# A change to a kernel

A Trainium2 kernel in Tile for eight cores. Each change is traced through the code before it is run; then its result is given, and at the end why.

## The inputs

From the reference program:

~~~python
D_MODEL = 1024
BATCH = 1
SEQ = 512
DEPTH = 1
PLE_DIM = 256
D_MIX = D_MODEL
CONV_CH = D_MIX // 2
CONV_GROUPS = 8
CONV_WIDTH = 31
ATTN_WIDTH = D_MIX - CONV_CH
HEAD_DIM = 64
N_HEADS = ATTN_WIDTH // HEAD_DIM
ROT_DIM = HEAD_DIM // 4
ROPE_THETA = 500000.0
MOBA_BLOCK = 256
MOBA_TOPK = 3
Q_CHUNK = 16
N_GROUPS = 4
EXPERTS_PER_GROUP = 8
N_EXPERTS = N_GROUPS * EXPERTS_PER_GROUP
TOPK_IN_GROUP = 2
D_EXPERT = D_MODEL // 4
IN_COLS = 2 * CONV_CH + 3 * ATTN_WIDTH
EPS = 1e-6
kernel_name = 'hymba_conformer_moba_hmoe_block'
_drawn_inputs = setup_float32
def setup_float32(seed: int = 0) -> dict:
    key = jax.random.key(0)
    ks = jax.random.split(key, 24)
    f32 = jnp.float32
    nrm = lambda k, shape, s: jax.random.normal(k, shape, f32) * s
    L = DEPTH
    return {
        'x': nrm(ks[0], (BATCH, SEQ, D_MODEL), 1.0),
        'p': nrm(ks[1], (DEPTH, BATCH, SEQ, PLE_DIM), 1.0),
        'g_mix': 1.0 + nrm(ks[2], (L, D_MODEL), 0.02),
        'w_in': nrm(ks[3], (L, D_MODEL, IN_COLS), D_MODEL ** -0.5),
        'w_dw': nrm(ks[4], (L, CONV_WIDTH, CONV_CH), CONV_WIDTH ** -0.5),
        'b_dw': nrm(ks[5], (L, CONV_CH), 0.02),
        'conv_ln_g': 1.0 + nrm(ks[6], (L, CONV_CH), 0.02),
        'conv_ln_b': nrm(ks[7], (L, CONV_CH), 0.02),
        'beta_conv': 1.0 + nrm(ks[8], (L, CONV_CH), 0.02),
        'beta_attn': 1.0 + nrm(ks[9], (L, ATTN_WIDTH), 0.02),
        'w_out': nrm(ks[10], (L, D_MIX, D_MODEL), D_MIX ** -0.5),
        'g_ffn': 1.0 + nrm(ks[11], (L, D_MODEL), 0.02),
        'w_group': nrm(ks[12], (L, D_MODEL, N_GROUPS), D_MODEL ** -0.5),
        'b_group': nrm(ks[13], (L, N_GROUPS), 0.01),
        'w_erouter': nrm(ks[14], (L, N_GROUPS, D_MODEL, EXPERTS_PER_GROUP), D_MODEL ** -0.5),
        'b_erouter': nrm(ks[15], (L, N_GROUPS, EXPERTS_PER_GROUP), 0.01),
        'w_gate': nrm(ks[16], (L, N_EXPERTS, D_MODEL, D_EXPERT), D_MODEL ** -0.5),
        'w_up': nrm(ks[17], (L, N_EXPERTS, D_MODEL, D_EXPERT), D_MODEL ** -0.5),
        'w_down': nrm(ks[18], (L, N_EXPERTS, D_EXPERT, D_MODEL), D_EXPERT ** -0.5),
        'g_ple': 1.0 + nrm(ks[19], (L, D_MODEL), 0.02),
        'w_ple_gate': nrm(ks[20], (L, D_MODEL, D_MODEL), D_MODEL ** -0.5),
        'b_ple_gate': nrm(ks[21], (L, D_MODEL), 0.02),
        'w_ple_proj': nrm(ks[22], (L, PLE_DIM, D_MODEL), PLE_DIM ** -0.5),
        'g_final': 1.0 + nrm(ks[23], (D_MODEL,), 0.02),
    }
def setup_float32(seed=0):
    import zlib
    import numpy as np
    out = dict(_drawn_inputs(seed))
    spreads = {}
    factors = {'conv_ln_g': 10.525,
     'conv_ln_b': 11.102,
     'beta_conv': 11.3,
     'beta_attn': 10.546,
     'b_group': 31.334,
     'b_erouter': 34.079,
     'g_ple': 64.0,
     'b_ple_gate': 64.0,
     'g_final': 8.495,
     'g_ffn': 4.983}
    for name, (base, spread) in spreads.items():
        noise = np.random.default_rng([zlib.crc32(name.encode()), seed]).standard_normal(out[name].shape)
        drawn = base * np.exp(spread * noise) if base else spread * noise
        out[name] = __import__('jax').numpy.asarray(drawn.astype(out[name].dtype))
    for name, factor in factors.items():
        out[name] = (out[name] * factor).astype(out[name].dtype)
    return out
def setup_inputs():
    return {k: jnp.asarray(v).astype(jnp.bfloat16) for k, v in setup_float32(0).items()}
~~~

## The kernel

This version passes the check below. Parts that the changes do not touch are left out, as marked.

~~~python
import numpy as np
import concourse.bass as bass
from concourse import mybir
F32 = mybir.dt.float32
BF = mybir.dt.bfloat16
H16 = mybir.dt.float16
ALU = mybir.AluOpType
AF = mybir.ActivationFunctionType
AX = mybir.AxisListType
PE_T, ACT_T, DVE_T = mybir.EngineType.PE, mybir.EngineType.Activation, mybir.EngineType.DVE
CORES = ("core_a", "core_b", "hbm")
def input_shard_spec():
    return {
        "p": (None, None, CORES, None),
        "w_dw": (None, None, CORES),
        "b_dw": (None, CORES),
    }
def _rope_tables():
    pos = np.arange(512, dtype=np.float32)
    inv = np.power(np.float32(500000.0), -np.arange(0, 16, 2, dtype=np.float32) / 16)
    ang = pos[:, None] * inv[None, :]
    c, s = np.cos(ang).T, np.sin(ang).T
    C = np.ones((80, 512), np.float32)
    S = np.zeros((80, 512), np.float32)
    for b in (0, 64):
        C[b:b + 8] = c
        C[b + 8:b + 16] = c
        S[b:b + 8] = -s
        S[b + 8:b + 16] = s
    C[0:64] *= 0.125
    S[0:64] *= 0.125
    return np.stack([C, S], 1).astype(np.float16)
def kernel(tc, ins, outs):
    nc = tc.nc
    from contextlib import ExitStack
    with ExitStack() as es:
        sb = es.enter_context(tc.sbuf_pool(name="sb", bufs=1))
        tm = es.enter_context(tc.sbuf_pool(name="tm", bufs=8))
        with tc.manual_schedule():
# ... lines 40 to 46 stand in the diff
        for n in [n for n in pools if n in ("bank", "dbl", "sgl")][::-1]:
            pools.pop(n).release()
        for n, b in bufs.items():
            pools[n] = tc.alloc_tile_pool(name=n, bufs=b, space=bass.MemoryType.PSUM, reuse_waits="tile")
    psum(bank=8)
    def T(shape, dt, name, **k):
        if name in TMP:
            return tm.tile(shape, dt, name=name, tag="t")
        if name in EARLY:
            if "ea" not in pools:
                pools["ea"] = tc.alloc_tile_pool(name="ea", bufs=1)
            return pools["ea"].tile(shape, dt, name=name, **k)
        if name in LATE:
            if "la" not in pools:
                pools["ea"].release()
                pools["la"] = tc.alloc_tile_pool(name="la", bufs=1, reuse_waits="tile")
            return pools["la"].tile(shape, dt, name=name, **k)
        return sb.tile(shape, dt, name=name, **k)
    def P(shape=(128, 512), dt=F32, name="bank"):
        pool = pools["bank"] if "bank" in pools else pools["sgl"]
        return pool.tile(list(shape), dt, name=name, tag="bank")
    def D():
        return pools["dbl"].tile([128, 4, 256], F32, name="dbl", tag="dbl")
    V, S, G, PE, SY = nc.vector, nc.scalar, nc.gpsimd, nc.tensor, nc.sync
    out = outs[0]
    yr = T([128, 4, 64], H16, "yr")
    ar = T([128, 4, 64], H16, "ar")
# ... lines 74 to 82 stand in the diff
def _main(tc, nc, ins, out, T, P, D, psum, V, S, G, PE, SY, cc, yr, ar, hr, ge, er, fr):
    sems = cc.sems
    x = ins["x"][0]
    xa = T([128, 4, 1024], BF, "xa")
    xv = x.rearrange("(t p) d -> p t d", p=128)
    for t in range(4):
        SY.dma_start(out=xa[:, t, :], in_=xv[:, t, :])
    prB = T([32, 64], BF, "prB")
    S.dma_start(out=prB[0:31, :], in_=ins["w_dw"][0])
    S.dma_start(out=prB[31:32, :], in_=ins["b_dw"][:, :])
    pcol = T([128, 5, 8], BF, "pcol")
    def pload(i, n, eng=SY):
        src = ins[n][0] if len(ins[n].shape) == 2 else ins[n][:]
        eng.dma_start(out=pcol[:, i, :], in_=src.rearrange("(p k) -> p k", k=8))
    pload(0, "g_mix", S)
    pid = nc.sync.partition_id()
    wi = T([128, 8, 5, 64], BF, "wi")
    wv = ins["w_in"][0].rearrange("(p k) (c n) -> p k c n", k=8, c=5)
    for c in (0, 1, 2, 3, 4):
        SY.dma_start(out=wi[:, :, c, :], in_=wv[:, :, c, bass.ds(pid * 64, 64)])
    tab = T([80, 2, 512], H16, "tab")
    SY.dma_start(out=tab[:], in_=nc.inline_tensor(_rope_tables(), "rope")[:, :, :])
    ccol = T([128, 4, 4], BF, "ccol")
    for i, n in enumerate(("conv_ln_g", "conv_ln_b", "beta_conv", "beta_attn")):
        SY.dma_start(out=ccol[:, i, :], in_=ins[n][0].rearrange("(p a) -> p a", a=4))
    xo = T([64, 1024], BF, "xo")
    SY.dma_start(out=xo[:], in_=x[bass.ds(pid * 64, 64), :])
    po = T([64, 256], BF, "po")
    SY.dma_start(out=po[:], in_=ins["p"][0, 0])
    wo = T([128, 8, 1024], BF, "wo")
    wov = ins["w_out"][0].rearrange("(h p a) d -> h p a d", h=2, a=4)
    SY.dma_start(out=wo[:, 0:4], in_=wov[0])
    wr = T([128, 4, 8, 8], BF, "wr")
    SY.dma_start(out=wr[:], in_=ins["w_erouter"][0].rearrange("g (p k) e -> p g k e", k=8))
    wrg = T([128, 8, 4], BF, "wrg")
    SY.dma_start(out=wrg[:], in_=ins["w_group"][0].rearrange("(p k) g -> p k g", k=8))
    for i, n in ((1, "g_ffn"), (2, "g_ple"), (3, "g_final"), (4, "b_ple_gate")):
        pload(i, n)
    brow = T([1, 36], BF, "brow")
    SY.dma_start(out=brow[:, 0:4], in_=ins["b_group"][:, :])
    SY.dma_start(out=brow[:, 4:36], in_=ins["b_erouter"][:, :, :].rearrange("o g e -> o (g e)"))
    wg = T([128, 4, 8, 256], BF, "wg")
    wu = T([128, 4, 8, 256], BF, "wu")
    wd = T([128, 4, 2, 1024], BF, "wd")
    wpg = T([128, 8, 1024], BF, "wpg")
    wpp = T([128, 2, 1024], BF, "wpp")
    def load_e(dst, n, es):
        k = dst.shape[2]
        for e in es:
            w = ins[n][0, bass.ds(pid + 8 * e, 1)]
            SY.dma_start(out=dst[:, e], in_=w.rearrange("o (p k) n -> p (o k) n" if k == 8 else "o (k p) n -> p (o k) n", k=k))
# ... lines 134 to 139 stand in the diff
                    pattern=[[-1, 128]], channel_multiplier=1)
    wz = T([128, 512], BF, "wz")
    V.memset(wz[:], 0.0)
    onesf = T([128, 128], F32, "onesf")
    V.memset(onesf[:], 1.0)
    onesb = T([128, 1], BF, "onesb")
    V.memset(onesb[:], 1.0)
    mhalf = T([128, 4], F32, "mhalf")
    V.memset(mhalf[:], -0.5)
    scr1 = T([128, 1], F32, "scr1")
    G.tensor_tensor(scr1[:], onesf[:, 0:1], mhalf[:, 0:1], op=ALU.pow)
    idb = T([128, 128], BF, "idb")
    V.tensor_copy(idb[:], ident[:])
    idh = T([128, 128], H16, "idh")
    V.tensor_copy(idh[:], ident[:])
    perm = T([128, 80], H16, "perm")
    V.memset(perm[:], 0.0)
    for b in (0, 64):
        V.tensor_copy(perm[:, b:b + 8], idh[:, b + 8:b + 16])
        V.tensor_copy(perm[:, b + 8:b + 16], idh[:, b:b + 8])
    cmask = T([128, 128], BF, "cmask")
    G.memset(cmask[:], 0.0)
    G.affine_select(out=cmask[:], in_=cmask[:], compare_op=ALU.is_ge, fill=-1e30, base=0,
                    pattern=[[-1, 128]], channel_multiplier=1)
    U2 = T([128, 286], H16, "U2")
    V.memset(U2[0:64, 0:30], 0.0)
    scr2 = T([128, 1], F32, "scr2")
    S.activation(scr2[:], mhalf[:, 0:1], AF.Exp)
    def warm(n, w=512):
        b = P()
        for _ in range(n):
            PE.matmul(b[:, 0:w], wz[:, 0:128], wz[:, 0:w], start=True, stop=True)
    warm(5)
    wdw = T([128, 32], F32, "wdw")
    pB_ps = P([64, 32], BF)
    PE.transpose(pB_ps[:], prB[:], idb[0:32, 0:32])
    V.tensor_copy(wdw[0:64], pB_ps[:])
    S.copy(wdw[64:128], pB_ps[:])
    warm(6)
    dg = T([128, 31, 128], H16, "dg")
    def diag(j, eng):
        eng.tensor_scalar(dg[:, j, :], (ident if eng is G else idh)[:], wdw[:, j:j + 1], 0.5, op0=ALU.mult, op1=ALU.mult)
    gmf = T([128, 8], F32, "gmf")
    V.tensor_copy(gmf[:], pcol[:, 0, :])
    for j in range(0, 4):
        diag(j, G)
# ... lines 186 to 193 left out
    def sq_act(t, c0, c1, col):
        S.activation(junk[0][:, c0:c1], xa[:, t, c0:c1], AF.Square, scale=1.0 / 32, accum_out=ssq[:, col:col + 1])
    def sq_dve(t, c0, c1, col):
        V.scalar_tensor_tensor(junk[1][:, c0:c1], xa[:, t, c0:c1], 1.0 / 1024, xa[:, t, c0:c1], op0=ALU.mult, op1=ALU.mult, accum_out=ssq[:, col:col + 1])
    def norm_pow(t):
        if t == 3:
            G.tensor_scalar(ssq[:, t:t + 1], ssq[:, t:t + 1], ssq[:, 4:5], 1e-6, op0=ALU.add, op1=ALU.add)
        else:
            G.tensor_scalar(ssq[:, t:t + 1], ssq[:, t:t + 1], 1e-6, None, op0=ALU.add)
        G.tensor_tensor(rstd[:, t:t + 1], ssq[:, t:t + 1], mhalf[:, 0:1], op=ALU.pow)
    def norm_d(t):
        drs[t] = T([128, 128], H16, f"dr{t}")
        V.tensor_scalar(drs[t][:], idh[:], rstd[:, t:t + 1], None, op0=ALU.mult)
    tps = {}
    def norm_tr(t):
        xk = xa[:, t, :].rearrange("p (m k) -> p k m", k=8)
        for h in range(2):
            tp = P([128, 4, 128])
            for k in range(4):
                PE.matmul(tp[:, k, :], xk[:, h * 4 + k, :], drs[t][:], start=True, stop=True)
            tps[t, h] = tp
    def norm_e(t, h, eng):
        cs = slice(t * 128, (t + 1) * 128)
        tp = tps[t, h]
        if eng is V:
            V.tensor_tensor(hT[:, 4 * h:4 * h + 4, cs], tp[:], pcol[:, 0, 4 * h:4 * h + 4].unsqueeze(2).to_broadcast([128, 4, 128]), op=ALU.mult)
        else:
            for k in range(4):
                S.activation(hT[:, 4 * h + k, cs], tp[:, k, :], AF.Copy, scale=gmf[:, 4 * h + k:4 * h + k + 1])
# ... lines 223 to 249 left out
    for j in range(4, 16):
        diag(j, G)
# ... lines 252 to 256 left out
    p_ag = P()
# ... lines 258 to 260 left out
    S.activation(th[:], p_ag[64:128], AF.Tanh, scale=0.5)
    p_qk = P()
    proj(p_qk, 128, 256, 0, 512)
    V.scalar_tensor_tensor(U2[0:64, 30:286], th[:, 0:256], 1.0, p_ag[0:64, 0:256], op0=ALU.add, op1=ALU.mult)
    V.scalar_tensor_tensor(U2[64:128, 0:286], th[:, 226:512], 1.0, p_ag[0:64, 226:512], op0=ALU.add, op1=ALU.mult)
    qkr = T([128, 512], H16, "qkr")
    S.copy(qkr[:], p_qk[:])
# ... lines 268 to 271 left out
    p_v = P([128, 4, 64])
# ... lines 273 to 276 left out
    S.copy(vt[:], p_v[:])
    S.copy(kT[:], qkr[64:128])
    V.tensor_tensor(t1[:], qkr[0:80], tab[:, 0, :], op=ALU.mult)
    p_y = P([128, 256])
    p_rt = P([80, 512])
# ... lines 282 to 285 left out
    V.tensor_tensor(t2[:], p_rt[:], tab[:, 1, :], op=ALU.mult)
    V.tensor_tensor(kT[0:16], t1[64:80], t2[64:80], op=ALU.add)
    V.tensor_tensor(qT[:], t1[0:64], t2[0:64], op=ALU.add)
    ys = T([64, 512], H16, "ys")
    S.activation(ys[:, 0:256], p_y[0:64], AF.Identity, bias=wdw[0:64, 31:32])
    S.activation(ys[:, 256:512], p_y[64:128], AF.Identity, bias=wdw[64:128, 31:32])
    cc.remote_dma_broadcast_einops(yr[:], ys[:].rearrange_multi_partition("(b a) t -> b a t", a=4), remote_sem=sems[0], rearrange="R b a (S f) -> S (R b) a f")
    onesh = T([128, 128], H16, "onesh")
    V.memset(onesh[:], 1.0 / 512)
    iota = T([128, 256], H16, "iota")
    G.iota(iota[:], pattern=[[1, 256]], base=1, channel_multiplier=0, allow_small_or_imprecise_dtypes=True)
    ltri = T([128, 128], BF, "ltri")
    G.memset(ltri[:], 1.0)
    G.affine_select(out=ltri[:], in_=ltri[:], compare_op=ALU.is_gt, fill=0.0, base=0,
                    pattern=[[1, 128]], channel_multiplier=-1)
    wrf = T([128, 8, 36], F32, "wrf")
    G.tensor_tensor(wrf[:, :, 0:4], wrg[:], pcol[:, 1, :].unsqueeze(2).to_broadcast([128, 8, 4]), op=ALU.mult)
    for g in range(4):
        G.tensor_tensor(wrf[:, :, 4 + 8 * g:12 + 8 * g], wr[:, g], pcol[:, 1, :].unsqueeze(2).to_broadcast([128, 8, 8]), op=ALU.mult)
    bf_ = T([1, 36], F32, "bf_")
    G.tensor_copy(bf_[:], brow[:])
    bsel = T([128, 16], BF, "bsel")
    onesq = T([128, 128], BF, "onesq")
    G.memset(onesq[:], 1.0)
# ... lines 310 to 313 left out
    for i in (3, 2, 1, 0):
        W = (i + 1) * 128
        s = P()
        PE.matmul(s[:, 0:W], qT[:, i * 128:W], kT[:, 0:W], start=True, stop=False)
        PE.matmul(s[:, i * 128:W], idb[:], cmask[:], start=False, stop=True)
        sps[i] = s
    def a_max(i):
        W = (i + 1) * 128
        V.tensor_reduce(nm[:, i:i + 1], sps[i][:, 0:W], axis=AX.X, op=ALU.max, negate=True)
    def a_exp(i):
        W = (i + 1) * 128
        prs[i] = T([128, W], H16, f"pr{i}")
        S.activation(prs[i][:], sps[i][:, 0:W], AF.Exp, bias=nm[:, i:i + 1], accum_out=rs[:, i:i + 1])
    def a_rec(i):
        V.reciprocal(rs[:, i:i + 1], rs[:, i:i + 1])
        dns[i] = T([128, 128], H16, f"dr{i}")
        V.tensor_scalar(dns[i][:], idh[:], rs[:, i:i + 1], None, op0=ALU.mult)
    def a_tr(i, act):
        tp = P([128, 4, 128])
        for j in range(i + 1):
            PE.matmul(tp[:, j, :], prs[i][:, j * 128:(j + 1) * 128], dns[i][:], start=True, stop=True)
        dst = PT[:, 0:i + 1, i * 128:(i + 1) * 128]
        if act:
            S.copy(dst, tp[:, 0:i + 1, :])
        else:
            V.tensor_copy(dst, tp[:, 0:i + 1, :])
    def bcn(t, n):
        return t.unsqueeze(1).to_broadcast([t.shape[0], n, 64])
    def stat(sq, n, dst_ps, ones):
        for r in range(n):
            PE.matmul(dst_ps, sq[:, r, :], ones, start=(r == 0), stop=(r == n - 1))
    def rpow(pp, n, eps, name):
        m = T([64, 1], F32, name + "m")
        V.tensor_scalar(m[:], pp, 1.0 / n, eps, op0=ALU.mult, op1=ALU.add)
        r = T([64, 1], F32, name + "r")
        G.tensor_tensor(r[:], m[:], mhalf[0:64, 0:1], op=ALU.pow)
        return r
    def bcast(r, K, name):
        d = T([64, 64], F32, name + "d")
        V.tensor_scalar(d[:], ident[0:64, 0:64], r[:], None, op0=ALU.mult)
        b = P([K, 64])
        PE.matmul(b[:], onesf[0:64, 0:K], d[:], start=True, stop=True)
# ... lines 356 to 361 stand in the diff
    a_max(1)
    a_rec(3)
    a_exp(2)
    a_max(0)
    a_exp(1)
    a_exp(0)
    xoT = T([128, 8, 64], F32, "xoT")
    xok = xo[:].rearrange("p (m k) -> p k m", k=8)
# ... lines 370 to 405 stand in the diff
    V.scalar_tensor_tensor(cu[:], tz[:], 1.0, z[:], op0=ALU.add, op1=ALU.mult)
    csq = T([128, 4, 64], BF, "csq")
# ... lines 408 to 413 stand in the diff
    def wout(h, d0, d1, p_x):
        for d in range(d0, d1):
            for r in range(4):
# ... lines 417 to 435 stand in the diff
    for k in range(2):
        PE.transpose(tpp[:, k, :], po[:, k * 128:(k + 1) * 128], idb[0:64, 0:64])
    PE.matmul(p_b[:], onesf[0:1, 0:64], bf_[:], start=True, stop=True)
# ... lines 439 to 458 stand in the diff
    S.activation(sq2[:], x2[:], AF.Square)
# ... lines 460 to 470 stand in the diff
    tp2 = [P([64, 4, 128], BF) for _ in range(2)]
    for k in range(8):
        PE.transpose(tp2[k // 4][:, k % 4, :], x2g[:, k, :], idb[:])
    def h2_out(h):
        S.activation(h2[h][:], tp2[h][:], AF.Copy, scale=r2[:])
    def h2_send(h):
        cc.remote_dma_broadcast_einops(hr[h][:], h2[h][:].rearrange("p k f -> p (k f)").rearrange_multi_partition("(b a) f -> b a f", a=4), remote_sem=sems[2 if h == 0 else 9], repeat="R b a f -> S (R b) a f")
    h2_out(0)
    h2_send(0)
    lg = T([64, 36], F32, "lg")
    V.scalar_tensor_tensor(lg[:], p_l[:], r2[:], bb[:], op0=ALU.mult, op1=ALU.add)
    gneg = T([64, 1], F32, "gneg")
    V.tensor_reduce(gneg[:], lg[:, 0:4], axis=AX.X, op=ALU.max, negate=True)
    gex = T([64, 4], F32, "gex")
    gsum = T([64, 1], F32, "gsum")
    S.activation(gex[:], lg[:, 0:4], AF.Exp, bias=gneg[:], accum_out=gsum[:])
    h2_out(1)
    gm = T([64, 4], F32, "gm")
    V.tensor_scalar(gm[:], lg[:, 0:4], gneg[:], 0.0, op0=ALU.add, op1=ALU.is_lt)
    em = T([64, 4, 8], F32, "em")
    V.scalar_tensor_tensor(em[:], gm[:].unsqueeze(2).to_broadcast([64, 4, 8]), -1e30,
                           lg[:, 4:36].rearrange("p (g e) -> p g e", g=4), op0=ALU.mult, op1=ALU.add)
    emf = em[:].rearrange("p g e -> p (g e)")
    top = T([64, 8], F32, "top")
    V.max(top[:], emf)
    nt = T([64, 1], F32, "nt")
    V.tensor_scalar(nt[:], top[:, 0:1], -1.0, None, op0=ALU.mult)
    ex = T([64, 32], F32, "ex")
    S.activation(ex[:], emf, AF.Exp, bias=nt[:])
    den = T([64, 1], F32, "den")
    V.scalar_tensor_tensor(ex[:], emf, top[:, 1:2], ex[:], op0=ALU.is_ge, op1=ALU.mult, accum_out=den[:])
    V.tensor_tensor(den[:], den[:], gsum[:], op=ALU.mult)
    V.reciprocal(den[:], den[:])
    gt = T([64, 8, 4], H16, "gt")
# ... lines 505 to 510 stand in the diff
    V.tensor_scalar(mk[:], ge[:], 0.0, None, op0=ALU.is_gt)
# ... lines 512 to 519 stand in the diff
    for a in range(4):
        PE.matmul(prank[:], ltri[:], mk[:, a, :].unsqueeze(1).to_broadcast([128, 4, 4]), start=(a == 0), stop=False)
    for a in range(3):
        PE.matmul(prank[:, a + 1:4, :], idb[:], mk[:, a, :].unsqueeze(1).to_broadcast([128, 3 - a, 4]), start=False, stop=(a == 2))
    pcnt = P([128, 8])
    PE.matmul(pcnt[:], onesq[:], wz[:, 0:8], start=True, stop=False)
    PE.matmul(pcnt[:, 0:4], onesq[:], msum[:], start=False, stop=False)
    for e in range(3):
        PE.matmul(pcnt[:, 5 + e:8], onesq[:], msum[:, e:e + 1].to_broadcast([128, 3 - e]), start=False, stop=(e == 2))
    rank = T([128, 4, 4], F32, "rank")
    V.scalar_tensor_tensor(rank[:], prank[:], 1.0, mk[:], op0=ALU.add, op1=ALU.mult)
    cnt = T([1, 8], mybir.dt.int32, "cnt")
    V.tensor_scalar(cnt[:, 0:4], pcnt[0:1, 0:4], 1.0, float(CAP), op0=ALU.max, op1=ALU.min)
    V.tensor_scalar(cnt[:, 4:8], pcnt[0:1, 4:8], float(SLOTS), None, op0=ALU.min)
    pcnt_s = T([128, 8], F32, "pcnt_s")
    V.tensor_copy(pcnt_s[:], pcnt[:])
    why = "the counts are clamped to this range on DVE"
    n_pe = nc.values_load_multi_w_load_instructions(cnt[0:1, 0:4], engines=[PE_T], min_val=1, max_val=CAP, skip_runtime_bounds_check_because=why)[1]
    n_ev = nc.values_load_multi_w_load_instructions(cnt[0:1, 0:4], engines=[ACT_T], min_val=1, max_val=CAP, skip_runtime_bounds_check_because=why)[1]
    o_ev = nc.values_load_multi_w_load_instructions(cnt[0:1, 4:8], engines=[DVE_T], min_val=0, max_val=SLOTS, skip_runtime_bounds_check_because=why)[1]
    def shp(eng, r, step, num, n):
        eng.move_shape([eng.shape_register(r)], [[(step, num), (1, n)]])
    se = [T([128, 4, CAP], BF, f"se{i}") for i in range(4)]
    def mk_sel(e):
        for a in range(4):
            V.tensor_scalar(se[e][:, a, :], iota[:, 0:CAP], rank[:, a, e:e + 1], None, op0=ALU.is_equal)
    mk_sel(0)
# ... lines 547 to 566 stand in the diff
        b = D()
        for k in range(4):
            for a in range(4):
                PE.matmul(sreg(b[:, k, 0:CAP], PE, e), hr[h][:, a, k * 128:(k + 1) * 128], sreg(se[e][:, a, :], PE, e), start=(a == 0), stop=(a == 3))
        S.activation(sreg(hg[e % 2][:, 4 * h:4 * h + 4, 0:CAP], S, e), sreg(b[:, :, 0:CAP], S, e), AF.Copy)
    def expert(e):
        b = D()
        for m in range(4):
            w = wg if m < 2 else wu
            for k in range(8):
                PE.matmul(sreg(b[:, m, 0:CAP], PE, e), w[:, e, k, (m % 2) * 128:(m % 2 + 1) * 128], sreg(hg[e % 2][:, k, 0:CAP], PE, e), start=(k == 0), stop=(k == 7))
        t, g, h = tg[e % 2], gu[e % 2], hd[e % 2]
        shp(S, 4, 256, 2, n_ev[e])
        S.activation(sreg(t[:, :, 0:CAP], S, 4), sreg(b[:, 0:2, 0:CAP], S, 4), AF.Tanh, scale=0.5)
        S.activation(sreg(g[:, :, 0:CAP], S, e), sreg(b[:, :, 0:CAP], S, e), AF.Copy)
        V.scalar_tensor_tensor(t[:, :, 0:CAP], t[:, :, 0:CAP], 1.0, g[:, 0:2, 0:CAP], op0=ALU.add, op1=ALU.mult)
        V.tensor_tensor(h[:, :, 0:CAP], t[:, :, 0:CAP], g[:, 2:4, 0:CAP], op=ALU.mult)
    def down(e):
        h_ = hd[e % 2]
        for h in range(2):
            b = D()
            for c in range(4):
                d = 4 * h + c
                for m in range(2):
                    PE.matmul(sreg(b[:, c, 0:CAP], PE, e), wd[:, e, m, d * 128:(d + 1) * 128], sreg(h_[:, m, 0:CAP], PE, e), start=(m == 0), stop=(m == 1))
            S.activation(sreg(yt[:, 4 * h:4 * h + 4, 0:CAP], S, e), sreg(b[:, :, 0:CAP], S, e), AF.Copy, scale=0.5)
        V.tensor_copy(yT[:, :, bass.ds(o_ev[e], CAP)], yt[:, :, 0:CAP])
    cc.wait_inc(sems[2], 16, acquire=[hr[0][:]])
    gather(0, 0)
    mk_sel(1)
    gather(1, 0)
    cc.wait_inc(sems[9], 16, acquire=[hr[1][:]])
# ... lines 599 to 602 left out
    expert(0)
    ocol = T([128, 4], F32, "ocol")
    V.tensor_copy(ocol[:], pcnt_s[:, 4:8])
    pk = T([128, 4, 4], F32, "pk")
    V.tensor_tensor(pk[:], mk[:], ocol[:].unsqueeze(1).to_broadcast([128, 4, 4]), op=ALU.mult)
    V.tensor_tensor(pk[:], pk[:], rank[:], op=ALU.add)
    pos = T([128, 4], F32, "pos")
    V.tensor_reduce(pos[:], pk[:], axis=AX.X, op=ALU.add)
    gtok = T([128, 4], F32, "gtok")
    V.tensor_reduce(gtok[:], ge[:], axis=AX.X, op=ALU.add)
    seg = T([128, 4, SLOTS], BF, "seg")
    for a in range(4):
        V.tensor_scalar(seg[:, a, :], iota[:], pos[:, a:a + 1], gtok[:, a:a + 1], op0=ALU.is_equal, op1=ALU.mult)
    gather(2, 0)
    gather(2, 1)
    expert(1)
    down(0)
    gather(3, 0)
    gather(3, 1)
    expert(2)
    down(1)
    sT = T([128, 2, 4, 128], BF, "sT")
    def sel_t(src, s_):
        b = P([128, 4, 128], BF)
        for a in range(4):
            PE.transpose(b[:, a, :], src[:, a, s_ * 128:(s_ + 1) * 128], idb[:])
        V.tensor_copy(sT[:, s_], b[:])
    sel_t(seg, 0)
    expert(3)
    down(2)
    sel_t(seg, 1)
# ... lines 634 to 639 stand in the diff
            PE.transpose(b[:, d, :], yT[:, d, s_ * 128:(s_ + 1) * 128], idb[:])
        if s_:
            V.tensor_copy(yb[:, s_, :], b[:].rearrange("p a b -> p (a b)"))
        else:
            S.copy(yb[:, s_, :], b[:].rearrange("p a b -> p (a b)"))
    for a in range(4):
        for h in range(2):
            b = P()
            for r in range(2):
                PE.matmul(b[:], sT[:, r, a, :], yb[:, r, h * 512:(h + 1) * 512], start=(r == 0), stop=(r == 1 and h == 0))
            if h:
                PE.matmul(b[:], idb[:], ysds[a][:, 512:1024], start=False, stop=True)
                S.copy(ysds[a][:, 512:1024], b[:])
            else:
                V.tensor_tensor(ysds[a][:, 0:512], b[:], ysds[a][:, 0:512], op=ALU.add)
        cc.remote_dma_broadcast_einops(er[a][:], ysds[a][:].rearrange_multi_partition("(S b) f -> S b f", S=8), remote_sem=sems[4 + a], rearrange="R S b f -> S (R b) f")
    p_pp = P([128, 8, 64])
    for d in range(8):
        for k in range(2):
# ... lines 659 to 664 stand in the diff
        cc.wait_inc(sems[4 + a], 16, acquire=[er[a][:]])
        for k in range(8):
# ... lines 667 to 711 stand in the diff
~~~

## The check

Each version is built for the chip and then run in the instruction-level simulator with its race detector on. The run must end, and the outputs must be finite and agree with the reference within bounds. A version can fail by a data race, a semaphore race, a deadlock, NaN or inf, wrong values, a read of memory that it has not written, or a refusal by the build. The simulator fills memory that was never written with NaN and refuses most reads of bytes that still belong to an earlier tile. Tile gives a tile its slot at its first write; tiles of one tag take their slots in the order in which the code first writes them, while other ready work may be reordered; a deadlock over slots is found when the kernel is built.

## Change 1, to the kernel above

~~~diff
--- before.py
+++ after.py
@@ -40,7 +40,7 @@
             _body(tc, nc, ins, outs, sb, tm)
 TMP = {"t1", "t2", "th", "yc", "ysq", "z", "tz", "cu", "csq", "asq", "sq2", "sq3", "lt", "sq4", "x4g", "x2g", }
 EARLY = {"wo", "xa", "wi", "qkr", "hT", "dg", "tab", "junk0", "junk1", "PT", "pr0", "pr1", "pr2", "pr3", "U2", "dr0", "dr1", "dr2", "dr3"}
-LATE = {"yT", "hg0", "hg1", "yt", "tg0", "tg1", "gu0", "gu1", "hd0", "hd1", "se0", "se1", "se2", "se3", "seg", "sT", "yb", "ysd0", "ysd1", "ysd2", "ysd3", "x3", "x4", "fo", "x3g"}
+LATE = {"yT", "hg0", "hg1", "yt", "tg0", "tg1", "gu0", "gu1", "hd0", "hd1", "se0", "se1", "se2", "se3", "seg", "sex", "sT", "yb", "ysd0", "ysd1", "ysd2", "ysd3", "x3", "x4", "fo", "x3g"}
 def _body(tc, nc, ins, outs, sb, tm):
     pools = {}
     def psum(**bufs):
@@ -74,9 +74,9 @@
     hr = [T([128, 4, 512], BF, f"hr{i}") for i in range(2)]
     ge = T([128, 4, 4], H16, "ge")
     er = [T([128, 1024], BF, f"er{i}") for i in range(4)]
-    fr = T([64, 8, 1024], BF, "fr")
-    shared = [t[:] for t in (yr, ar, *hr, ge, *er, fr)]
-    with tc.collective(replica_groups=[list(range(8))], shared_outs=shared, sems=10) as cc:
+    fr = [T([128, 1024], BF, f"fr{i}") for i in range(4)]
+    shared = [t[:] for t in (yr, ar, *hr, ge, *er, *fr)]
+    with tc.collective(replica_groups=[list(range(8))], shared_outs=shared, sems=13) as cc:
         _main(tc, nc, ins, out, T, P, D, psum, V, S, G, PE, SY, cc, yr, ar, hr, ge, er, fr)
     psum()
     pools["la"].release()
@@ -134,6 +134,7 @@
     def hold(dst):
         V.memset(dst, 0.0)
     SY.dma_start(out=wo[:, 4:8], in_=wov[1])
+    load_e(wg, "w_gate", range(3))
     ident = T([128, 128], F32, "ident")
     G.memset(ident[:], 0.0)
     G.affine_select(out=ident[:], in_=ident[:], compare_op=ALU.not_equal, fill=1.0, base=0,
@@ -356,6 +357,8 @@
         return b
     def ccolb(i):
         return ccol[:, i, :].unsqueeze(2).to_broadcast([128, 4, 64])
+    def fl(t):
+        return t[:].rearrange("p a b -> p (a b)")
     a_max(3)
     a_max(2)
     a_exp(3)
@@ -370,36 +373,38 @@
     tpx = P([128, 8, 64], BF)
     for k in range(8):
         PE.transpose(tpx[:, k, :], xok[:, k, :], idb[0:64, 0:64])
+    cc.wait_inc(sems[0], 16, acquire=[yr[:]])
+    pmn = P([128, 64])
+    for r in range(4):
+        PE.matmul(pmn[:], onesh[:], yr[:, r, :], start=(r == 0), stop=(r == 3))
+    yc = T([128, 4, 64], F32, "yc")
+    V.tensor_tensor(yc[:], yr[:], bcn(pmn[:], 4), op=ALU.subtract)
+    hold(wg[0:1, 3, 0, 0:1])
+    load_e(wg, "w_gate", (3,))
+    load_e(wu, "w_up", (0, 1))
+    ysq = T([128, 4, 64], BF, "ysq")
+    S.activation(ysq[:], yc[:], AF.Square)
     a_tr(3, False)
     a_rec(2)
-    cc.wait_inc(sems[0], 16, acquire=[yr[:]])
-    pmn = P([128, 64])
+    pv_ = P([64, 1])
+    stat(ysq, 4, pv_[:], onesb[:])
     a_tr(2, True)
-    for r in range(4):
-        PE.matmul(pmn[:], onesh[:], yr[:, r, :], start=(r == 0), stop=(r == 3))
+    lr = rpow(pv_[:], 512, 1e-6, "lr")
     a_rec(1)
     a_rec(0)
-    yc = T([128, 4, 64], F32, "yc")
-    V.tensor_tensor(yc[:], yr[:], bcn(pmn[:], 4), op=ALU.subtract)
-    ysq = T([128, 4, 64], BF, "ysq")
-    S.activation(ysq[:], yc[:], AF.Square)
+    V.tensor_tensor(yc[:], yc[:], ccolb(0), op=ALU.mult)
     a_tr(1, False)
     a_tr(0, True)
-    pv_ = P([64, 1])
-    stat(ysq, 4, pv_[:], onesb[:])
-    lr = rpow(pv_[:], 512, 1e-6, "lr")
+    lrb = bcast(lr, 128, "lr_")
     p_o = P([64, 512])
     for j in range(4):
         PE.matmul(p_o[:, j * 128:512], vt[:, j, :], PT[:, j, j * 128:512], start=(j == 0), stop=(j == 3))
+    z = T([128, 4, 64], F32, "z")
+    V.tensor_tensor(z[:], yc[:], bcn(lrb[:], 4), op=ALU.mult)
+    V.tensor_tensor(z[:], z[:], ccolb(1), op=ALU.add)
     at = T([64, 512], H16, "at")
     S.copy(at[:], p_o[:])
     cc.remote_dma_broadcast_einops(ar[:], at[:].rearrange_multi_partition("(b a) t -> b a t", a=4), remote_sem=sems[1], rearrange="R b a (S f) -> S (R b) a f")
-    S.copy(xoT[:], tpx[:])
-    V.tensor_tensor(yc[:], yc[:], ccolb(0), op=ALU.mult)
-    lrb = bcast(lr, 128, "lr_")
-    z = T([128, 4, 64], F32, "z")
-    V.tensor_tensor(z[:], yc[:], bcn(lrb[:], 4), op=ALU.mult)
-    V.tensor_tensor(z[:], z[:], ccolb(1), op=ALU.add)
     tz = T([128, 4, 64], F32, "tz")
     S.activation(tz[:], z[:], AF.Tanh, scale=0.5)
     cu = T([128, 4, 64], F32, "cu")
@@ -408,6 +413,7 @@
     S.activation(csq[:], cu[:], AF.Square, scale=0.5)
     mix = T([128, 8, 64], H16, "mix")
     V.scalar_tensor_tensor(mix[:, 0:4], cu[:], 0.5, ccolb(2), op0=ALU.mult, op1=ALU.mult)
+    S.copy(xoT[:], tpx[:])
     pc = P([64, 1])
     stat(csq, 4, pc[:], onesb[:])
     rc = rpow(pc[:], 512, 1e-6, "rc")
@@ -417,19 +423,33 @@
                 w = wo[:, 4 * h + r, :].rearrange("p (m k) -> p k m", k=8)[:, d, :]
                 PE.matmul(p_x[:, d, :], w, mix[:, 4 * h + r, :], start=(r == 0), stop=(r == 3))
     pxc = P([128, 8, 64])
-    wout(0, 0, 8, pxc)
-    rcb = bcast(rc, 128, "rc_")
-    hold(wg[0:1, 0, 0, 0:1])
-    load_e(wg, "w_gate", range(4))
-    rcs = T([128, 64], F32, "rcs")
-    S.copy(rcs[:], rcb[:])
-    xc = T([128, 8, 64], F32, "xc")
-    V.tensor_tensor(xc[:], pxc[:], bcn(rcs[:], 8), op=ALU.mult)
-    V.tensor_tensor(xc[:], xc[:], xoT[:], op=ALU.add)
+    wout(0, 0, 4, pxc)
     cc.wait_inc(sems[1], 16, acquire=[ar[:]])
     asq = T([128, 4, 64], BF, "asq")
     S.activation(asq[:], ar[:], AF.Square)
     V.tensor_tensor(mix[:, 4:8], ar[:], ccolb(3), op=ALU.mult)
+    hold(wu[0:1, 2, 0, 0:1])
+    load_e(wu, "w_up", (2, 3))
+    load_e(wd, "w_down", range(4))
+    wout(0, 4, 8, pxc)
+    pa = P([64, 1])
+    stat(asq, 4, pa[:], onesb[:])
+    rcb = bcast(rc, 128, "rc_")
+    rcs = T([128, 64], F32, "rcs")
+    S.copy(rcs[:], rcb[:])
+    ra = rpow(pa[:], 512, 1e-6, "ra")
+    pxa = P([128, 8, 64])
+    wout(1, 0, 4, pxa)
+    xc = T([128, 8, 64], F32, "xc")
+    V.tensor_tensor(xc[:], pxc[:], bcn(rcs[:], 8), op=ALU.mult)
+    rab = bcast(ra, 128, "ra_")
+    rabs = T([128, 64], F32, "rabs")
+    S.copy(rabs[:], rab[:])
+    wout(1, 4, 8, pxa)
+    V.tensor_tensor(xc[:], xc[:], xoT[:], op=ALU.add)
+    x2 = T([128, 8, 64], F32, "x2")
+    V.tensor_tensor(x2[:], pxa[:], bcn(rabs[:], 8), op=ALU.mult)
+    V.tensor_tensor(x2[:], x2[:], xc[:], op=ALU.add)
     poT = T([128, 2, 64], BF, "poT")
     tpp = P([128, 2, 64], BF)
     p_b = P([64, 36])
@@ -439,20 +459,6 @@
     bb = T([64, 36], F32, "bb")
     S.copy(bb[:], p_b[:])
     S.copy(poT[:], tpp[:])
-    V.tensor_reduce(bsel[:], ident[:].rearrange("p (r b) -> p b r", r=8), axis=AX.X, op=ALU.max)
-    hold(wu[0:1, 0, 0, 0:1])
-    load_e(wu, "w_up", range(4))
-    pa = P([64, 1])
-    stat(asq, 4, pa[:], onesb[:])
-    ra = rpow(pa[:], 512, 1e-6, "ra")
-    pxa = P([128, 8, 64])
-    wout(1, 0, 8, pxa)
-    rab = bcast(ra, 128, "ra_")
-    rabs = T([128, 64], F32, "rabs")
-    S.copy(rabs[:], rab[:])
-    x2 = T([128, 8, 64], F32, "x2")
-    V.tensor_tensor(x2[:], pxa[:], bcn(rabs[:], 8), op=ALU.mult)
-    V.tensor_tensor(x2[:], x2[:], xc[:], op=ALU.add)
     def colbc(i):
         return pcol[:, i, :].unsqueeze(2).to_broadcast([128, 8, 64])
     sq2 = T([128, 8, 64], BF, "sq2")
@@ -460,11 +466,11 @@
     x2g = T([128, 8, 64], BF, "x2g")
     V.tensor_tensor(x2g[:], x2[:], colbc(1), op=ALU.mult)
     p_l = P([64, 36])
-    for k in range(4):
+    for k in range(2):
         PE.matmul(p_l[:], x2[:, k, :], wrf[:, k, :], start=(k == 0), stop=False)
     p2 = P([64, 1])
     stat(sq2, 8, p2[:], onesb[:])
-    for k in range(4, 8):
+    for k in range(2, 8):
         PE.matmul(p_l[:], x2[:, k, :], wrf[:, k, :], start=False, stop=(k == 7))
     r2 = rpow(p2[:], 1024, 1e-6, "r2")
     h2 = [T([64, 4, 128], BF, f"h2{i}") for i in range(2)]
@@ -505,6 +511,19 @@
     V.tensor_scalar(gt[:].rearrange("p s g -> p g s"), ex[:].rearrange("p (g s) -> p g s", g=4), den[:], None, op0=ALU.mult)
     cc.remote_dma_broadcast_einops(ge[:], gt[:].rearrange("p s g -> p (s g)").rearrange_multi_partition("(b a) f -> b a f", a=4), remote_sem=sems[3], rearrange="R b a (S g) -> S (R b) a g")
     h2_send(1)
+    V.tensor_reduce(bsel[:], ident[:].rearrange("p (r b) -> p b r", r=8), axis=AX.X, op=ALU.max)
+    tg = [T([128, 2, 256], BF, f"tg{i}") for i in range(2)]
+    gu = [T([128, 4, 256], BF, f"gu{i}") for i in range(2)]
+    yt = T([128, 8, 256], BF, "yt")
+    for i in range(2):
+        V.memset(tg[i][:], 0.0)
+        V.memset(gu[i][:], 0.0)
+    V.memset(yt[:], 0.0)
+    yT = T([128, 8, 512], BF, "yT")
+    G.memset(yT[:], 0.0)
+    ysds = [T([128, 1024], BF, f"ysd{a}") for a in range(4)]
+    for a in range(4):
+        G.memset(ysds[a][:], 0.0)
     cc.wait_inc(sems[3], 16, acquire=[ge[:]])
     CAP, SLOTS = 192, 256
     mk = T([128, 4, 4], BF, "mk")
@@ -512,8 +531,7 @@
     msum = T([128, 4], BF, "msum")
     with nc.allow_low_precision("counts up to 4 are exact in bf16"):
         V.tensor_reduce(msum[:], mk[:].rearrange("p a e -> p e a"), axis=AX.X, op=ALU.add)
-    hold(wd[0:1, 0, 0, 0:1])
-    load_e(wd, "w_down", range(4))
+    hold(wpg[0:1, 0, 0:1])
     SY.dma_start(out=wpg[:], in_=ins["w_ple_gate"][0].rearrange("(p k) n -> p k n", k=8))
     SY.dma_start(out=wpp[:], in_=ins["w_ple_proj"][0].rearrange("(k p) n -> p k n", p=128))
     prank = P([128, 4, 4])
@@ -547,20 +565,8 @@
     for e in range(4):
         PE.move_shape([PE.shape_register(e)], [[(1, n_pe[e])]])
         shp(S, e, 256, 4, n_ev[e])
-    ysds = [T([128, 1024], BF, f"ysd{a}") for a in range(4)]
-    for a in range(4):
-        G.memset(ysds[a][:], 0.0)
-    yT = T([128, 8, 512], BF, "yT")
-    G.memset(yT[:], 0.0)
     hg = [T([128, 8, 256], BF, f"hg{i}") for i in range(2)]
-    tg = [T([128, 2, 256], BF, f"tg{i}") for i in range(2)]
-    gu = [T([128, 4, 256], BF, f"gu{i}") for i in range(2)]
     hd = [T([128, 2, 256], BF, f"hd{i}") for i in range(2)]
-    yt = T([128, 8, 256], BF, "yt")
-    G.memset(yt[:], 0.0)
-    for i in range(2):
-        G.memset(tg[i][:], 0.0)
-        G.memset(gu[i][:], 0.0)
     psum(dbl=3, sgl=2)
     sreg = lambda ap, eng, r: ap.shape_from_register(eng.shape_register(r))
     def gather(e, h):
@@ -634,6 +640,85 @@
     down(3)
     psum(bank=8)
     yb = T([128, 2, 1024], BF, "yb")
+    flag = T([1, 1], F32, "flag")
+    ftot = T([1, 1], F32, "ftot")
+    iflag = T([1, 1], mybir.dt.int32, "iflag")
+    V.tensor_reduce(flag[:], pcnt_s[0:1, 0:4], axis=AX.X, op=ALU.max)
+    V.tensor_tensor(ftot[:], pcnt_s[0:1, 3:4], pcnt_s[0:1, 7:8], op=ALU.add)
+    V.tensor_scalar(ftot[:], ftot[:], float(CAP - SLOTS), None, op0=ALU.add)
+    V.tensor_tensor(flag[:], flag[:], ftot[:], op=ALU.max)
+    V.tensor_scalar(iflag[:], flag[:], float(-CAP), 0.0, op0=ALU.add, op1=ALU.max)
+    over = nc.values_load(iflag[0:1, 0:1], engines=[PE_T, ACT_T, DVE_T], min_val=0, max_val=512, skip_runtime_bounds_check_because="a clamped count of tokens")
+    with tc.If(over > 0):
+        rem = T([128, 4], F32, "rem")
+        rem2 = T([128, 4], F32, "rem2")
+        remb = T([128, 4], BF, "remb")
+        pk2 = T([128, 4, 4], F32, "pk2")
+        V.tensor_scalar(pk2[:], rank[:], float(CAP), None, op0=ALU.is_gt)
+        V.tensor_reduce(rem[:], pk2[:], axis=AX.X, op=ALU.max)
+        V.tensor_scalar(rem2[:], pos[:], float(SLOTS), None, op0=ALU.is_gt)
+        V.tensor_tensor(rem[:], rem[:], rem2[:], op=ALU.max)
+        V.tensor_copy(remb[:], rem[:])
+        pr2 = P([128, 5])
+        PE.matmul(pr2[:], onesq[:], wz[:, 0:5], start=True, stop=False)
+        for a in range(4):
+            PE.matmul(pr2[:, 0:4], ltri[:], remb[:, a:a + 1].to_broadcast([128, 4]), start=False, stop=False)
+            PE.matmul(pr2[:, 4:5], onesq[:], remb[:, a:a + 1], start=False, stop=False)
+        for a in range(3):
+            PE.matmul(pr2[:, a + 1:4], idb[:], remb[:, a:a + 1].to_broadcast([128, 3 - a]), start=False, stop=(a == 2))
+        V.scalar_tensor_tensor(rem2[:], pr2[:, 0:4], 1.0, rem[:], op0=ALU.add, op1=ALU.mult)
+        icnt = T([1, 1], mybir.dt.int32, "icnt")
+        V.tensor_copy(icnt[:], pr2[0:1, 4:5])
+        nrem = nc.values_load(icnt[0:1, 0:1], engines=[PE_T, ACT_T, DVE_T], min_val=0, max_val=512, skip_runtime_bounds_check_because="a count of tokens")
+        gebx = T([128, 4, 4], BF, "gebx")
+        V.tensor_scalar(gebx[:], ge[:], 0.5, None, op0=ALU.mult)
+        sex = T([128, 4, 128], BF, "sex")
+        sTx, hgx = yt[:, 0:4, 0:128], hg[0]
+        def extra():
+            for a in range(4):
+                V.tensor_scalar(sex[:, a, :], iota[:, 0:128], rem2[:, a:a + 1], None, op0=ALU.is_equal)
+            V.tensor_scalar(rem2[:], rem2[:], -128.0, None, op0=ALU.add)
+            for h in range(2):
+                b = P([128, 4, 128])
+                for k in range(4):
+                    for a in range(4):
+                        PE.matmul(b[:, k, :], hr[h][:, a, k * 128:(k + 1) * 128], sex[:, a, :], start=(a == 0), stop=(a == 3))
+                S.copy(hgx[:, 4 * h:4 * h + 4, 0:128], b[:])
+            b = P([128, 4, 128], BF)
+            for a in range(4):
+                PE.transpose(b[:, a, :], sex[:, a, :], idb[:])
+            S.copy(sTx, b[:])
+            py = [P(), P()]
+            for e in range(4):
+                w_ = P([128, 128])
+                for a in range(4):
+                    PE.matmul(w_[:], gebx[:, a, e:e + 1].to_broadcast([128, 128]), sex[:, a, :], start=(a == 0), stop=(a == 3))
+                b = P([128, 4, 128])
+                for m in range(4):
+                    w = wg if m < 2 else wu
+                    for k in range(8):
+                        PE.matmul(b[:, m, :], w[:, e, k, (m % 2) * 128:(m % 2 + 1) * 128], hgx[:, k, 0:128], start=(k == 0), stop=(k == 7))
+                t, g, h_ = tg[0][:, :, 0:128], gu[0][:, :, 0:128], hd[0][:, :, 0:128]
+                S.activation(t, b[:, 0:2], AF.Tanh, scale=0.5)
+                S.copy(g, b[:])
+                V.scalar_tensor_tensor(t, t, 1.0, g[:, 0:2], op0=ALU.add, op1=ALU.mult)
+                V.tensor_tensor(t, t, g[:, 2:4], op=ALU.mult)
+                V.tensor_tensor(h_, t, w_[:].unsqueeze(1).to_broadcast([128, 2, 128]), op=ALU.mult)
+                for h in range(2):
+                    for m in range(2):
+                        PE.matmul(py[h][:], h_[:, m, :], wd[:, e, m, h * 512:(h + 1) * 512], start=(e == 0 and m == 0), stop=(e == 3 and m == 1))
+            for h in range(2):
+                S.copy(yb[:, 0, h * 512:(h + 1) * 512], py[h][:])
+            for a in range(4):
+                for h in range(2):
+                    b = P()
+                    PE.matmul(b[:], sTx[:, a, :], yb[:, 0, h * 512:(h + 1) * 512], start=True, stop=True)
+                    V.tensor_tensor(ysds[a][:, h * 512:(h + 1) * 512], b[:], ysds[a][:, h * 512:(h + 1) * 512], op=ALU.add)
+        extra()
+        with tc.If(nrem > 128):
+            extra()
+        with tc.If(nrem > 256):
+            extra()
     for s_ in range(2):
         b = P([128, 8, 128], BF)
         for d in range(8):
@@ -659,6 +744,9 @@
             PE.matmul(p_pp[:, d, :], wpp[:, k, :].rearrange("p (m k) -> p k m", k=8)[:, d, :], poT[:, k, :], start=(k == 0), stop=(k == 1))
     pp = T([128, 8, 64], F32, "pp")
     S.activation(pp[:], p_pp[:], AF.Copy, scale=0.5)
+    bhalf = T([128, 8], F32, "bhalf")
+    V.tensor_scalar(bhalf[:], pcol[:, 4, :], 0.5, None, op0=ALU.mult)
+    fo = T([64, 1024], BF, "fo")
     x3 = T([128, 8, 64], F32, "x3")
     pm = P([128, 8, 16, 4])
     for a in range(4):
@@ -667,45 +755,52 @@
             PE.matmul(pm[:, k, :, a], er[a][:].rearrange("p (m k) -> p k m", k=8)[:, k, :], bsel[:], start=True, stop=True)
     V.tensor_tensor(x3[:], pm[:].rearrange("p k b a -> p k (b a)"), x2[:], op=ALU.add)
     sq3 = T([128, 8, 64], BF, "sq3")
-    S.activation(sq3[:], x3[:], AF.Square)
     x3g = T([128, 8, 64], BF, "x3g")
     V.tensor_tensor(x3g[:], x3[:], colbc(2), op=ALU.mult)
+    S.activation(sq3[:], x3[:], AF.Square)
+    p_t = [P([128, 4, 64]) for _ in range(2)]
+    def pleg(h, ds):
+        for d in ds:
+            for k in range(8):
+                PE.matmul(p_t[h][:, d, :], wpg[:, k, :].rearrange("p (m k) -> p k m", k=8)[:, 4 * h + d, :], x3g[:, k, :], start=(k == 0), stop=(k == 7))
     p3 = P([64, 1])
+    pleg(0, (0,))
     stat(sq3, 8, p3[:], onesb[:])
     r3 = rpow(p3[:], 1024, 1e-6, "r3")
-    p_t = P([128, 8, 64])
-    for d in range(8):
-        for k in range(8):
-            PE.matmul(p_t[:, d, :], wpg[:, k, :].rearrange("p (m k) -> p k m", k=8)[:, d, :], x3g[:, k, :], start=(k == 0), stop=(k == 7))
+    pleg(0, (1, 2, 3))
+    pleg(1, (0, 1))
+    r3b = bcast(r3, 128, "r3_")
+    pleg(1, (2, 3))
+    r3s = T([128, 64], F32, "r3s")
+    S.copy(r3s[:], r3b[:])
     lt = T([128, 8, 64], F32, "lt")
-    r3b = bcast(r3, 128, "r3_")
-    r3s = T([128, 64], F32, "r3s")
-    V.tensor_copy(r3s[:], r3b[:])
-    V.tensor_tensor(lt[:], p_t[:], bcn(r3s[:], 8), op=ALU.mult)
-    V.tensor_tensor(lt[:], lt[:], colbc(4), op=ALU.add)
-    S.activation(lt[:], lt[:], AF.Tanh, scale=0.5)
-    V.scalar_tensor_tensor(lt[:], lt[:], 1.0, pp[:], op0=ALU.add, op1=ALU.mult)
     x4 = T([128, 8, 64], F32, "x4")
-    V.tensor_tensor(x4[:], x3[:], lt[:], op=ALU.add)
     sq4 = T([128, 8, 64], BF, "sq4")
-    S.activation(sq4[:], x4[:], AF.Square)
+    x4g = T([128, 8, 64], BF, "x4g")
+    hs = [slice(0, 4), slice(4, 8)]
+    for h in range(2):
+        V.tensor_tensor(lt[:, hs[h]], p_t[h][:], bcn(r3s[:], 4), op=ALU.mult)
+        for k in range(4 * h, 4 * h + 4):
+            S.activation(lt[:, k, :], lt[:, k, :], AF.Tanh, scale=0.5, bias=bhalf[:, k:k + 1])
     p4 = P([64, 1])
-    stat(sq4, 8, p4[:], onesb[:])
+    tps4 = [P([64, 512], BF) for _ in range(2)]
+    for h in range(2):
+        V.scalar_tensor_tensor(lt[:, hs[h]], lt[:, hs[h]], 1.0, pp[:, hs[h]], op0=ALU.add, op1=ALU.mult)
+        V.tensor_tensor(x4[:, hs[h]], x3[:, hs[h]], lt[:, hs[h]], op=ALU.add)
+        S.activation(sq4[:, hs[h]], x4[:, hs[h]], AF.Square)
+        for r in range(4 * h, 4 * h + 4):
+            PE.matmul(p4[:], sq4[:, r, :], onesb[:], start=(r == 0), stop=(r == 7))
     r4 = rpow(p4[:], 1024, 1e-6, "r4")
-    x4g = T([128, 8, 64], F32, "x4g")
-    V.tensor_tensor(x4g[:], x4[:], colbc(3), op=ALU.mult)
-    fo = T([64, 1024], BF, "fo")
+    for h in range(2):
+        V.tensor_tensor(x4g[:, hs[h]], x4[:, hs[h]], pcol[:, 3, hs[h]].unsqueeze(2).to_broadcast([128, 4, 64]), op=ALU.mult)
+        for k in range(4):
+            PE.transpose(tps4[h][:, k * 128:(k + 1) * 128], x4g[:, h * 4 + k, :], idb[:])
+    ov = out[0].rearrange("(r p) d -> p r d", p=64)
     fov = fo[:].rearrange("p (m k) -> p k m", k=8)
-    for h in range(2):
-        tp = P([64, 512])
-        for k in range(4):
-            PE.transpose(tp[:, k * 128:(k + 1) * 128], x4g[:, h * 4 + k, :], ident[:])
-        if h:
-            V.tensor_scalar(fov[:, 4:8, :], tp[:].rearrange("p (k m) -> p k m", k=4), r4[:], None, op0=ALU.mult)
-        else:
-            S.activation(fov[:, 0:4, :], tp[:].rearrange("p (k m) -> p k m", k=4), AF.Copy, scale=r4[:])
-    cc.remote_dma_broadcast_einops(fr[:], fo[:], remote_sem=sems[8], repeat="R p f -> S p R f")
-    cc.wait_inc(sems[8], 16, acquire=[fr[:]])
-    ov = out[0].rearrange("(r p) d -> p r d", p=64)
-    SY.dma_start(out=ov[:, 0:4, :], in_=fr[:, 0:4, :])
-    S.dma_start(out=ov[:, 4:8, :], in_=fr[:, 4:8, :])
+    S.activation(fov[:, 0:4, :], tps4[0][:].rearrange("p (k m) -> p k m", k=4), AF.Copy, scale=r4[:])
+    V.tensor_scalar(fov[:, 4:8, :], tps4[1][:].rearrange("p (k m) -> p k m", k=4), r4[:], None, op0=ALU.mult)
+    for q in range(4):
+        cc.remote_dma_broadcast_einops(fr[q][:], fo[16 * q:16 * q + 16, :], remote_sem=sems[8 if q == 0 else 9 + q], repeat="R b f -> S (R b) f")
+    for q in range(4):
+        cc.wait_inc(sems[8 if q == 0 else 9 + q], 16, acquire=[fr[q][:]])
+        (SY if q % 2 == 0 else S).dma_start(out=out[0].rearrange("(r q b) d -> q r b d", q=4, b=16)[q], in_=fr[q][:])
~~~

### Trace

1. The hunks in order.
   - LATE gains "sex".
   - fr becomes four [128,1024] BF tiles; sems goes from 10 to 13.
   - wg experts 0 to 2 load early, without a hold.
   - fl() is added (unused in the printed lines).
   - The conv statistics move ahead of the attention transposes; wg[3] and wu[0,1] load after hold(wg[0:1,3,0,0:1]).
   - xoT is copied later.
   - wout is split; wu[2,3] and wd load after hold(wu[0:1,2,0,0:1]).
   - The pa/ra/pxa/x2 block moves above the poT block; bsel moves later.
   - The p_l split changes from 4/4 to 2/6.
   - tg, gu, yt, yT and ysds are made earlier, with memsets on V and G.
   - The hold moves to wpg.
   - An overflow branch under tc.If is added.
   - The tail uses bhalf, per-half p_t, bf16 x4g and transposes, four fr broadcasts and four output DMAs.

2. Sizes of fr. Old: [64,8,1024] BF is 8·1024·2 = 16384 bytes per partition. New: 4·1024·2 = 8192 bytes. This shrinks by 8 KiB. sex adds 4·128·2 = 1024 bytes in "la". fo stays in "la". x4g shrinks from F32 to BF, but it is in TMP, whose slot is sized to the maximum. rem, rem2, remb, pk2, gebx, bhalf and flag together are under 300 bytes of data, though tiles pad to 32 bytes. Space closes.

3. Semaphores. sems[8], then 9+q for q = 1, 2, 3 gives 10, 11, 12; the highest index is 12 < 13. sems[9] remains with hr[1]. Each is used once per run, with a wait of 16. Does a broadcast of 16 rows raise the wait to 16? fo[16q:16q+16] with "R b f -> S (R b) f" writes 8·16 = 128 rows on each receiver, which matches fr[q]'s 128 partitions. The er, ge and yr broadcasts also wait for 16 with eight senders, so the count is the same form. Closes.

4. Output mapping. out rows are 64r + 16q + b from "(r q b) d -> q r b d" with q=4, b=16, so r=8. Partition R·16+b of fr[q] holds core R's fo row 16q+b, i.e. row 64R+16q+b. The DRAM side is [8,16,1024] and the SBUF side [128,1024]: element counts agree, 131072 each, but the shapes differ in rank. Does dma_start accept that? The printed earlier DMAs mostly match ranks: `prB[31:32,:]` from [1,64]; `pcol[:, i, :]` [128,8] from [128,8]; wg's `dst[:, e]` [128,8,256] from "p (o k) n", matched. The kernel rearranges explicitly to equal shapes elsewhere. A rank mismatch here could be refused if the builder insists on equal shapes. No printed line settles it; the element orders agree. The verdict does not rest on it.

5. Early wg load. Is wg's memory free? wg is T with name "wg", not in EARLY or LATE or TMP, so it lives in sb with bufs=1 under its own slot. No earlier writer exists, so no hold is needed; the old hold only delayed the load. hold(wg[0:1,3,0,0:1]) touches only expert 3, which the following DMA overwrites. The loads cover experts 0-2 then 3; wu 0,1 then 2,3; wd 0-3. All are complete before expert(0). wd's first DMA has no hold of its own, and follows on SY's queue. `range(3)` passes through `for e in es`. Closes.

6. Conv order. wait_inc on sems[0] now precedes a_tr(3). Could it deadlock across cores? The yr send precedes on every core and depends on nothing after. Banks: the "bank" tag has 8 slots under manual_schedule, so order is the code's order. After tpx come pmn, a_tr(3), pv_, a_tr(2), a_tr(1), a_tr(0), lrb, p_o. The four sps plus tpx are live first. Before sps came p_y and p_rt. Slots in round order: sps 3,2,1,0 (slots 0-3), tpx 4, pmn 5, tr3 6, pv_ 7, tr2 0 (sps[3], last read a_exp(3)), tr1 1 (sps[2], a_exp(2)), tr0 2, lrb 3 (sps[0], a_exp(0)), p_o 4.

7. Slot 4 is tpx's. Its reader `S.copy(xoT[:], tpx[:])` now comes after csq, hence after p_o's first write. If slots are strictly cyclic, p_o must wait for a copy on S that sits behind `S.copy(at[:], p_o[:])` in ACT order: a cycle. Is the choice cyclic? The Tile text says slots come from a free pool, so a released slot, such as pmn's 5, may serve instead. At p_o: pmn was read by yc (V, earlier), tr3 by its copy, pv_ by lr. With a free pool p_o takes one of those. Live at p_o: tpx, plus lrb (read by z, after p_o) and finishing transposes; that is within eight.

8. The old order shows which. Old: tpx 4, tr3 5, pmn 6, tr2 7, tr1 0, tr0 1, pv_ 2, p_o 3, and xoT was copied before lrb, which would take 4. So the passing code does not decide whether rotation is strict. Later tiles held long supply a test: pxc is live while rc, pa, rcb, pxa, rab, tpp and p_b follow. New count: pc, pxc, pa, rcb, pxa, rab, tpp, p_b; p_l would be a ninth after pc, whose reader rpow is earlier. tps in norm_tr are read in lines left out. Under rotation p_o would meet tpx; under free-pool allocation it would not. The documented scheme is a free pool, so no deadlock is established.

9. PSUM widths: p_t halves [128,4,64] F32 are 1024 bytes; pm [128,8,16,4] F32 is 2048; tps4 [64,512] BF 1024; pr2 20 bytes; py 2048 each. `extra()` holds py[0], py[1], w_ and b: four of eight. In the tail p_t×2, p3, r3b, p4, tps4×2 are seven, pm done. Closes.

10. Accumulation groups. p_t[h] groups run d by d, each closed. p4 is opened at r=0 and closed at r=7, while transposes go to other banks. In pr2, the start matmul covers all 5 columns with zeros, so column 4 and columns 0-3 accumulate under one start; the last one stops. The Trainium skill's PSUM page says a start clears bits over the whole bank by quadrant; here only one start is issued. w_'s and py's banks are their own. In `b[:, m, :]` each m group closes before the next. Closes.

11. bf16 transposes of x4g: input [128,64] BF, idb BF, output [64,128] BF: dtypes agree. The count is even and unit step, as the PSUM page's transpose rule requires. x4g in bf16 adds about 2^-9 relative error, and the output fo is bf16 anyway.

12. Tanh bias. Old: tanh(0.5(l+b)). New: 0.5·l + 0.5·b by bias=bhalf[:,k]. Equal. bhalf is F32, [128,1] per k. V reads lt half 1 write while S is on half 0: disjoint and tracked. Closes.

13. GpSimd operands: rpow passes m (SBUF) to G; yT and ysds memsets are SBUF. ysds, yT, tg, gu, yt are LATE: the first T of a LATE name releases "ea" and opens "la". It was se0 (before mk_sel); now it is tg0, after the last EARLY use? EARLY's last readers are wo (wout), PT (p_o), both above. `T` with an EARLY name is not called later. reuse_waits="tile" orders the reuse. G.memset yT may overlay wo, and waits for PE. Closes.

14. bsel moved: written by V before er's pm matmuls. mhalf, wz, onesq, iota unaffected. fl unused.

15. Overflow branch. Names: pos, rank, gtok exist; hg[0] is fully written for 0:128 by extra. sTx lies in yt, whose last read by V (yT copy) precedes. yT tokens past SLOTS: seg selects only iota ≤ 256, and se only ≤ CAP. A token with pos > 256 that has rank ≤ 192 is in rem; a token with rank > 192 but pos ≤ 256 would also land in seg. Is that a double count? pos = offset + rank, with offsets from raw counts: pcnt columns 5-7 sum msum without clamping, so pos > offset+CAP lies in the same expert's range. yT there was written by the CAP-wide copy only to offset+192, so slots beyond hold zeros or the prior tile, then overwritten by the next expert from its offset. Those slots come after down(e) writes CAP columns, so they stay zero from memset unless the earlier expert wrote stale yt tails; with e's counts above CAP, an earlier tail of at most 192 columns ends before offset+192. Zeros. Fine.

16. Does the branch fire? Counts over 512 tokens, top 2 of 8 in one of four groups: a core holds expert pid of each group, 4 experts, mean 32 each by 1024/32, total mean 128. The router bias is scaled by 34 (0.34 spread), so one expert above 192 is unlikely; the old version with CAP and SLOTS passes, so the branch computes nothing here. flag = max(counts, total −64) −192. ftot uses pcnt_s[3] + pcnt_s[7]: count 3 plus offset 3 = total. Correct; iflag is 0.

17. Register and If rules: values_load on PE, ACT and DVE engines only, while the If body holds only PE, ACT and DVE instructions; G is not used in it. T and P calls inside allocate slots under If; `yb[:,0]` is written in it and again after. Nested Ifs use nrem on the same engines. tensor_scalar's iflag is int32 from F32, as cnt was. `V.tensor_tensor(h_, t, w_...)` takes one PSUM input. `gebx[...].to_broadcast([128,128])` as stationary has step 0 on the free dim; partition stays dim 0. Legal.

18. Reads of gu, tg: the S shape writes 0:n; V reads 0:CAP, covered by the memset on V. The tile yt[:,:,0:CAP] likewise. Closes.

19. Weighing. No certain fault was met. The riskiest accesses are p_o's bank beside the late read of tpx, closed by allocation from the free pool, and the output DMA's unequal ranks, with equal element order. The overflow branch should not run, but it must build. The forecast is a pass, with deadlock at build as the main alternative.

Verdict before the run: it passes the check (chance of passing: 62 in 100).

### Result

The version passed the check.

## Why change 1 passed

A near version read memory that it had not written, or went out of bounds:

~~~text
concourse.bass_interp.WorkerFailure: Worker process crashed during simulation: 1 (exit code 1), 2 (exit code 1), 3 (exit code 1), 4 (exit code 1), 5 (exit code 1), 6 (exit code 1), 7 (exit code 1), 8 (exit code 1)
Worker 1 raised RuntimeError: Attempt to read data for sbuf tensor tg0_916 (id: 149) accessed memory that's potentially conflicting with
- tg0_790 (line 63, id: 128)
(The other workers' errors are in this exception's `raised`, and on stderr.)
~~~

From that version to this one:

~~~diff
--- before.py
+++ after.py
@@ -567,7 +567,4 @@
         shp(S, e, 256, 4, n_ev[e])
     hg = [T([128, 8, 256], BF, f"hg{i}") for i in range(2)]
-    tg = [T([128, 2, 256], BF, f"tg{i}") for i in range(2)]
-    gu = [T([128, 4, 256], BF, f"gu{i}") for i in range(2)]
-    hd = [T([128, 2, 256], BF, f"hd{i}") for i in range(2)]
     hd = [T([128, 2, 256], BF, f"hd{i}") for i in range(2)]
     psum(dbl=3, sgl=2)
~~~

The easiest place to break was `expert`. `S.activation(sreg(t[:, :, 0:CAP], S, 4), ...)` writes only as many columns as the expert's count, while `V.scalar_tensor_tensor(t[:, :, 0:CAP], ...)` reads all 192. The remaining columns must have been written through the same tile object. Here `tg` and `gu` are created once, before `V.memset(tg[i][:], 0.0)` and `V.memset(gu[i][:], 0.0)`, and `expert` uses those same tiles, so the memsets cover every column.

The near version kept a second `tg = [T([128, 2, 256], BF, f"tg{i}") for i in range(2)]` (and `gu`) after the memsets. That rebinds the names to new tiles with the same names in the same pool. The zeros belong to the first tiles. The message says so: a read for `tg0_916` met bytes still belonging to `tg0_790`. The message names tiles and not the instruction, but in the printed code the first read of `tg0` that can meet columns not yet written is that V instruction. The simulator's rule, given in the check's text, refuses most reads of bytes that still belong to an earlier tile. The duplicate `hd` line was harmless: the first `hd` tiles were never written, and `V.tensor_tensor(h[:, :, 0:CAP], ...)` writes all the columns that are later read.

On a chip. No chip run of this version is shown, and a pass in the simulator leaves that open.

The trace in hindsight. The forecast was right. Step 18 decided it: "covered by the memset on V" is the protection the near run shows, though it did not check that the memset tile is the tile read.

Step 5 overstates: "All are complete before expert(0)". `expert(0)` reads only expert 0 of `wg` and `wu`; `wd` is first read in `down(0)`, and nothing printed makes `expert(0)` wait for it.

Step 8 misplaces tiles without changing its conclusion. In the old code `a_tr(2, True)` writes its bank before the first matmul into `pmn`, so by first write tr2 takes slot 6 and `pmn` slot 7. `pxc` is not live through `rab`, `tpp` and `p_b` either: its last reader is the first write of `xc`, which V runs before it makes the operand of `rab`, and `tpp` and `p_b` come after `rab` on PE. `rc` is an SBUF tile; the PSUM tile is `pc`, written before `pxc`.

Step 16 rested on a guess: the old version's pass does not prove that no count exceeds CAP.

The result settles two doubts. The output DMA of step 4 builds with unequal ranks. The deadlock that strict rotation would have caused in steps 7 and 8, with `p_o` waiting on `tpx`, did not occur.

To carry over. When tile creation and its memset move earlier, check that no later line creates the name again before instructions that write part of the tile and read it all.
